# A change to a kernel

A Trainium2 kernel in raw Bass for eight cores. Each change is traced through the code before it is run; then its result is given, and at the end why.

## The inputs

From the reference program:

~~~python
D_MODEL = 1024
BATCH = 8
SEQ = 2048
DEPTH = 2
DEC_BATCH = 128
DEC_SEQ = 8
PAST_LEN = 16384
N_EVEN = (DEPTH + 1) // 2
N_ODD = DEPTH // 2
W_A = D_MODEL // 2
W_B = D_MODEL // 2
W_C = D_MODEL
CONV_A_WIDTH = 3
CONV_B_WIDTH = 31
POOL_WINDOWS = (2, 4, 8, 16)
N_POOL_GROUPS = len(POOL_WINDOWS)
POOL_GROUP = W_C // N_POOL_GROUPS
POOL_BUF = max(POOL_WINDOWS) - 1
PLE_DIM = 256
EVEN_SPLITS = (W_A, W_A, W_A, W_A, W_B, W_B, W_B)
IN_EVEN = sum(EVEN_SPLITS)
IN_ODD = 2 * W_C
EPS = 1e-6
def setup_inputs(seed: int = 0) -> dict:
    key = jax.random.key(seed)
    ks = jax.random.split(key, 24)
    f = jnp.float32
    n = lambda k, s, sc=1.0: (jax.random.normal(k, s, f) * sc).astype(f)
    return {
        "x_prompt": n(ks[0], (BATCH, SEQ, D_MODEL)),
        "x_sample": n(ks[1], (DEC_BATCH, DEC_SEQ, D_MODEL)),
        "state_conv_a": n(ks[2], (N_EVEN, DEC_BATCH, CONV_A_WIDTH - 1, W_A)),
        "state_conv_b": n(ks[3], (N_EVEN, DEC_BATCH, CONV_B_WIDTH - 1, W_B)),
        "state_pool": n(ks[4], (N_ODD, DEC_BATCH, POOL_BUF, W_C)),
        "p_prompt": n(ks[5], (DEPTH, BATCH, SEQ, PLE_DIM)),
        "p_sample": n(ks[6], (DEPTH, DEC_BATCH, DEC_SEQ, PLE_DIM)),
        "norm_g": 1.0 + n(ks[7], (DEPTH, D_MODEL), 0.02),
        "w_in_even": n(ks[8], (N_EVEN, D_MODEL, IN_EVEN), D_MODEL ** -0.5),
        "conv_a_w": n(ks[9], (N_EVEN, CONV_A_WIDTH, W_A), CONV_A_WIDTH ** -0.5),
        "conv_b_w": n(ks[10], (N_EVEN, CONV_B_WIDTH, W_B), CONV_B_WIDTH ** -0.5),
        "conv_b_bias": n(ks[11], (N_EVEN, W_B), 0.02),
        "ln_b_gamma": 1.0 + n(ks[12], (N_EVEN, W_B), 0.02),
        "ln_b_beta": n(ks[13], (N_EVEN, W_B), 0.02),
        "w_out_even": n(ks[14], (N_EVEN, W_A + W_B, D_MODEL), (W_A + W_B) ** -0.5),
        "w_in_odd": n(ks[15], (N_ODD, D_MODEL, IN_ODD), D_MODEL ** -0.5),
        "pool_map": n(ks[16], (N_ODD, N_POOL_GROUPS, POOL_GROUP, POOL_GROUP), POOL_GROUP ** -0.5),
        "pool_scale": 1.0 + n(ks[17], (N_ODD, W_C), 0.1),
        "w_out_odd": n(ks[18], (N_ODD, W_C, D_MODEL), W_C ** -0.5),
        "ple_proj": n(ks[19], (DEPTH, PLE_DIM, D_MODEL), PLE_DIM ** -0.5),
        "ple_gate": n(ks[20], (DEPTH, D_MODEL, D_MODEL), D_MODEL ** -0.5),
        "final_norm_g": 1.0 + n(ks[21], (D_MODEL,), 0.02),
    }
~~~

## The kernel

This version passes the check below. Parts that the changes do not touch are left out, as marked.

~~~python
import contextlib
import numpy as np
import concourse.bass as bass
import concourse.mybir as mybir
from concourse.bass_utils import run_bass_kernel_spmd
F32, BF16 = mybir.dt.float32, mybir.dt.bfloat16
ALU = mybir.AluOpType
AF = mybir.ActivationFunctionType
EPS = 1e-6
NCORES = 8
NSLOT = 4
GW = 612
PIECES = [("Fa0", 8), ("Fz0", 8), ("Fa1", 8), ("Fa2", 8), ("Fz1", 8), ("Fa3", 8)]
PIECES += [(f"A{half}{j}", 8) for j in range(4) for half in "ab"]
PIECES += [(f"O0{o}", 8) for o in range(4)] + [(f"G0{o}", 10) for o in range(4)]
PIECES += [(f"{n}{h * 2 + o}", k) for h in range(2) for n, k in (("U", 8), ("Z", 10)) for o in range(2)]
PIECES += [(f"O1{o}", 8) for o in range(4)] + [(f"G1{o}", 10) for o in range(4)]
CHUNKS = dict(PIECES)
OFFS = dict(zip([n for n, _ in PIECES], np.cumsum([0] + [128 * 256 * k for _, k in PIECES]).tolist()))
WTOTAL = sum(128 * 256 * k for _, k in PIECES)
class Unit:
    def __init__(self, kind, ti, npt):
        self.kind, self.ti = kind, ti
        self.S = kind == "S"
        self.T = 128 if self.S else 512
        self.first = not self.S and ti == 0
        self.last = self.S or ti == npt - 1
        self.odd = not self.S and ti % 2 == 1
        self.phase = 1 if self.S else ti // 2
    def v(self, ap):
        return ap.rearrange("p (s t) -> p s t", t=8) if self.S else ap
    def tap(self, ext, c, H, k):
        if not self.S:
            return ext[:, c, k:k + 512]
        L = H + 8
        return ext[:, c, 0:16 * L].rearrange("p (s l) -> p s l", l=L)[:, :, k:k + 8]
    def new(self, ext, c, H):
        return self.tap(ext, c, H, H)
def groups_of(it, un):
    st = it[0]
    if un.S:
        return {"N": 1, "F": 1, "C": 1, "A": 1, "ST": 1, "O": 1, "G": 2, "U": 1, "Z": 1, "M": 1}.get(st, 0)
    return {"N": 1, "F": 3, "C": 1, "A": 4, "ST": 2, "O": 1, "G": 2, "U4": 4, "U": 1, "Z": 1, "M": 1}.get(st, 0)
def master_plan(NPT):
    S = NPT
    P = [("P0", 0, 0)]
    def norm(u, i):
        return [("NR", u, (i, c)) for c in range(8)]
    def projections(order, after, lag=2):
        for k, f in enumerate(order):
            P.append(("F", *f))
            P.extend(after.get(f, []))
            if k >= lag:
                P.append(("C", *order[k - lag]))
    for t in range(NPT // 2):
        a, b = 2 * t, 2 * t + 1
        s = t == NPT // 2 - 1
        more = not s
        if t == 0:
            P += [("X", a, n) for n in range(4)] + [("N", a, 0)] + norm(a, 0)
            projections([(a, 0), (a, 1), (b, 0), (b, 1), (a, 2), (b, 2), (a, 3), (b, 3)],
                        {(a, 0): [("W4", 0, 0)] + [("X", b, n) for n in range(4)], (a, 1): [("N", b, 0)] + norm(b, 0)})
            P += [("C", a, 3), ("A", a, 0), ("C", b, 3), ("ST", a, 0), ("AD", a, 0), ("A", b, 0), ("ST", b, 0), ("AD", b, 0)]
            ys = [("Y", u, j) for u in (a, b) for j in range(4)]
            for j in range(1, 4):
                for u in (a, b):
                    n = 2 if j == 1 else 1
                    P += [("A", u, j)] + ys[:n] + [("AD", u, j)]
                    ys = ys[n:]
        else:
            projections([(u, j) for j in range(4) for u in (a, S)],
                        {(a, 0): [("N", a - 1, 2)] + norm(a - 2, 2) + [("SB", S, 0)], (a, 1): norm(a - 1, 2)})
            P += [("A", a, 0), ("C", a, 3), ("ST", a, 0), ("AD", a, 0), ("C", S, 3), ("ST", S, 0), ("A", S, 0), ("AD", S, 0)]
            P += [("X", b, n) for n in range(4)] + [("N", b, 0)] + norm(b, 0)
            projections([(b, j) for j in range(4)],
                        {(b, 1): [("Y", a, j) for j in range(4)], (b, 2): [("Y", S, j) for j in range(4)]})
            P += [("C", b, 2), ("A", a, 1), ("C", b, 3), ("AD", a, 1), ("A", S, 1), ("AD", S, 1), ("ST", b, 0)]
            P += [("A", b, 1), ("AD", b, 1), ("A", b, 0), ("Y", b, 0), ("AD", b, 0)]
            for j in range(2, 4):
                P += [("A", a, j), ("Y", b, j - 1), ("AD", a, j), ("A", S, j), ("AD", S, j), ("A", b, j)]
                P += ([("Y", b, 3)] if j == 3 else []) + [("AD", b, j)]
        group = (a, S, b) if s else (a, b)
        def block(st, l, h):
            out = []
            for u in group:
                out += [(st, u, (l, h))] if u == S else [(st, u, (l, c)) for c in range(4 * h, 4 * h + 4)]
            return out
        P += block("O", 0, 0) + block("O", 0, 1) + block("G", 0, 0)
        g = block("G", 0, 1)
        P += g[:-2] + [("N", a, 1)] + g[-2:] + ([("N", S, 1)] if s else [])
        P += [("UH", a, 0)] + norm(a, 1) + (norm(S, 1) if s else [])
        P += [("U4", a, 0), ("N", b, 1)] + norm(b, 1) + [("Z", a, c) for c in range(4)]
        P += [("UH", b, 0)] + [("PL", a, c) for c in range(4)]
        if s:
# ... lines 95 to 102 left out
        P += [("UH", b, 2)] + [("PL", a, c) for c in range(4, 8)]
        P += [("U", b, c) for c in range(4, 8)] + [("Z", a, c) for c in range(4, 8)]
        P += [("Z", S, 1), ("PL", S, 1)] if s else []
        P += [("UH", b, 3)] + [("PL", b, c) for c in range(4, 8)]
        P += [("M", a, c) for c in range(4, 8)]
        P += [("M", S, 1)] if s else []
        P += [("Z", b, c) for c in range(4, 8)] + [("M", b, c) for c in range(4, 8)]
        o = block("O", 1, 0) + block("O", 1, 1)
        if more:
            o[8:8] = [("X", a + 2, n) for n in range(2)]
            o += [("X", a + 2, n) for n in range(2, 4)] + [("X", S, n) for n in range(2)] + [("N", a + 2, 0), ("N", S, 0)]
        P += o + block("G", 1, 0)
        g = block("G", 1, 1)
        if more:
            nr = norm(a + 2, 0)
            P += g[:4] + g[4:5] + nr[0:2] + g[5:6] + nr[2:4] + [("N", a, 2)] + g[6:7] + nr[4:6] + g[7:8] + nr[6:8] + norm(S, 0)
# ... lines 119 to 122 left out
    st, u, i = it
# ... lines 124 to 151 left out
    st, u, i = it
# ... lines 153 to 187 left out
def build(NPT):
    S = NPT
    nc = bass.Bass("TRN2", target_bir_lowering=False)
    def din(name, shape):
        return nc.dram_tensor(name, list(shape), F32, kind="ExternalInput").ap()
    def dout(name, shape):
        return nc.dram_tensor(name, list(shape), F32, kind="ExternalOutput").ap()
# ... lines 195 to 198 left out
    PA = din("PA", [128, 4, 37]); PB = din("PB", [128, 8, 4]); w4 = din("w4", [128, 16, 8])
# ... lines 200 to 205 left out
    gscr = nc.dram_tensor("gscr", [NPT + 1, 4, 128 * GW], BF16).ap()
    es = contextlib.ExitStack()
    def sb(name, shape, dt=F32):
        return es.enter_context(nc.sbuf_tensor(name, list(shape), dt))
# ... lines 210 to 212 left out
    ycat2 = [sb(f"ycat{i}", [128, 8, 512], BF16) for i in range(2)]
    pT2 = [sb(f"pT{i}", [128, 2, 512], BF16) for i in range(2)]
    glu2 = [sb(f"glu{i}", [128, 4, GW], BF16) for i in range(2)]
    szb2 = sb("szb2", [128, 8, 512], BF16)
# ... lines 217 to 220 left out
    W4 = sb("W4", [128, 16, 8, 32], BF16)
# ... lines 222 to 237 left out
    glus = sb("glus", [128, 4, GW], BF16)
    cxes = sb("cxes", [128, 4, 160])
    ues = sb("ues", [128, 4, 368])
    gl32s = sb("gl32s", [128, 4, 128])
    lnms = sb("lnms", [128, 128]); rrs = sb("rrs", [128, 128])
    banks = [es.enter_context(nc.psum_tensor(f"bank{i}", [128, 512], F32)) for i in range(8)]
# ... lines 244 to 252 left out
    def bufs_of(u):
        b = Bufs()
        if u == S:
            b.hT, b.hbf, b.ycat, b.pT, b.szb = hTs, hbfs, ycats, pTs, szbs
            b.glu, b.cxe, b.ue, b.gl32, b.lnm, b.rr = glus, cxes, ues, gl32s[:], lnms, rrs
            b.sqx = ycats
        else:
            p, t = u % 2, u // 2
            b.hT = big[1] if p else big[2 * (t % 2)]
            b.hbf, b.ycat, b.pT, b.szb = hbf2[p], ycat2[p], pT2[p], szb2[:, 4 * p:4 * p + 4, :]
            b.glu, b.cxe, b.gl32, b.lnm, b.rr = glu2[p], cxe2[p], gl32, lnm2[p], rr2[p]
            b.ue = big[2 - 2 * (t % 2)][:, 4 * p:4 * p + 4, :]
            b.sqx = szb2 if u == 2 else b.ycat
        b.xb = b.ue
        b.lnr = b.rr
        b.xbb = b.ycat[:, 4:8, :]
        b.sq = b.ycat
        return b
    units = [Unit("P", t, NPT) for t in range(NPT)] + [Unit("S", NPT, NPT)]
    B = [bufs_of(u) for u in range(NPT + 1)]
    plan = master_plan(NPT)
    at_item = {it: n for n, it in enumerate(plan)}
    assert len(at_item) == len(plan)
    cawv = lambda j, k: pa[:, j, k:k + 1]
    biasv = lambda j: pa[:, j, 34:35]
# ... lines 278 to 281 left out
    def pieces_of(it):
        st, u, i = it
        t = units[u].phase
        if st == "F":
            t = (t, 1 if t and units[u].odd else 0)
            return [(t, f"Fa{i}"), (t, f"Fz{i // 2}")]
        if st == "A":
            t = (t, 1 if t and units[u].odd and i == 0 else 0)
            return [(t, f"Aa{i}"), (t, f"Ab{i}")]
        if st == "U4":
            return [(t, "U0"), (t, "U1")]
        two = lambda name, c: [(t, f"{name}{2 * c}"), (t, f"{name}{2 * c + 1}")] if u == S else [(t, f"{name}{c // 2}")]
        if st in ("U", "Z"):
            return two(st, i)
        if st == "M":
            return two("Z", i)
        if st in ("O", "G"):
            return two(f"{st}{i[0]}", i[1])
        return []
    first_group = {}
    ng = 0
    for it in plan:
        first_group[it] = ng
        ng += groups_of(it, units[it[1]])
    table = {}
    def count(kind, key, by=1):
        table.setdefault(kind, {})
        table[kind][key] = by * (len(table[kind]) + 1)
    for it in plan:
# ... lines 311 to 316 left out
    def at(kind, *key):
        return table[kind][key if len(key) > 1 else key[0]]
    def last_group(it):
        return first_group[it] + groups_of(it, units[it[1]]) - 1
    load_no, loads, first_use, wlast = {}, [], [], []
    for it in plan:
# ... lines 323 to 329 left out
    NL = len(loads)
    def loads_of(it):
        return [load_no[key] for key in pieces_of(it)]
    et_no, et_reader, c_no, c_item = {}, [], {}, []
    a_no, a_key, z_no, z_key, y_no, y_key = {}, [], {}, [], {}, []
    for it in plan:
        st, u, i = it
# ... lines 337 to 345 left out
        elif st == "A":
            a_no[(u, i)] = len(a_key); a_key.append((u, i))
        elif st == "Z":
            z_no[(u, i)] = len(z_key); z_key.append((u, i * 4 + 3) if u == S else (u, i))
    sp_plan, pool_plan = [], []
    issued = 0
    x4_at = {}
    for k, it in enumerate(c_item):
        place = at_item[("F", it[1], it[2])]
        if k >= 2:
            place = max(place, at_item[c_item[k - 2]])
        x4_at.setdefault(place, []).append((it[1], it[2]))
    for pos, it in enumerate(plan):
        st, u, i = it
        if st == "P0":
            sp_plan += [("x", 0, 0), ("PB",), ("x", 0, 1), ("cst",), ("w4",), ("x", 1, 0), ("x", 1, 1), ("PA",)]
        for n, use in enumerate(first_use):
            if use == it:
                upto = min(n + NSLOT, NL)
# ... lines 365 to 372 left out
            if i[0] == 0:
                pool_plan.append(("p", u, 1))
            elif u + 2 < S:
                pool_plan.append(("p", u + 2, 0))
        if st == "F":
            sp_plan.append(("g", u, i))
        for c in x4_at.get(pos, []):
            sp_plan.append(("x4", *c))
        if it == ("O", 0, (1, 0)):
            sp_plan += [("x", 2, 0), ("x", 2, 1)]
        if it == ("F", S, 2):
            sp_plan += [("x", 3, 0), ("x", 3, 1)]
        if st == "NR" and i[0] == 2:
            if u == S:
                sp_plan += [("y", S, 0)] if i[1] == 7 else []
            elif i[1] in (3, 7):
                sp_plan.append(("y", u, i[1] // 4))
        if it == ("F", S, 3):
# ... lines 391 to 393 left out
        if it in (("Y", S, 3), ("PL", S, 0)):
# ... lines 395 to 401 left out
    def dma_kind(d):
        if d[0] == "w":
            return f"ring{d[1] % NSLOT}", 1
        if d[0] in ("x", "y"):
            return (f"{d[0]}{d[1] % 2}{d[2]}" if d[1] != S else f"{d[0]}S"), 1
        if d[0] == "p":
            return "pS" if d[1] == S else f"p{d[1] % 2}", 1
        if d[0] in ("g", "x4"):
            return f"{d[0]}_{c_no[(d[1], d[2])] % 2}", 1
        if d[0] == "old":
            return "old", 2
        return d[0], 1
    dma_sem = {}
    for q, queue in (("sp", sp_plan), ("pool", pool_plan)):
        for d in queue:
# ... lines 417 to 421 left out
    sm = {kind: es.enter_context(nc.semaphore(f"s_{kind}")) for kind in table}
    class Waits:
        def __init__(self, e):
            self.e, self.seen = e, {}
        def wait_ge(self, kind, *key):
            v = at(kind, *key)
            if self.seen.get(kind, 0) < v:
                self.seen[kind] = v
                self.e.wait_ge(sm[kind], v)
        def landed(self, *d):
            kind = dma_sem[d]
            v = table[kind][d]
            if self.seen.get(kind, 0) < v:
                self.seen[kind] = v
                self.e.wait_ge(sm[kind], v)
    def conv_row(u):
        return GW if u == S else 544
    def cxi(un, j):
        return j if un.S else 0
    def slot_view(n):
        return ring[n % NSLOT][:, 0:256 * CHUNKS[loads[n][1]]].rearrange("p (k n) -> p k n", n=256)
    bank_free = {}
    for it in plan:
        st, u, i = it
        un = units[u]
# ... lines 447 to 478 left out
        elif st == "M":
            bank_free[g] = ("ym", (u, i * 4 + 3 if un.S else i))
    def bank(g):
        return banks[g % 8]
    def pe_program(pe):
        w = Waits(pe)
        def fresh(g):
            if g >= 8:
                kind, key = bank_free[g - 8]
                w.wait_ge(kind, *(key if isinstance(key, tuple) else (key,)))
            return bank(g)
        for it in plan:
            st, u, i = it
            un, b = units[u], B[u]
            T = un.T
# ... lines 494 to 496 left out
            if st == "N":
                bk = fresh(g)
                w.wait_ge("setup", 1)
                for c in range(8):
                    if i == 0:
                        w.wait_ge("sqx", u, c // (4 if un.S else 2))
                    else:
                        w.wait_ge("sqG", u, i - 1, c // (4 if un.S else 1))
                    src = b.sqx if i == 0 else b.sq
                    ins = pe.matmul(bk[:, 0:T], lhsT=onesb[:], rhs=src[:, c, 0:T], start=(c == 0), stop=(c == 7))
                ins.then_inc(sm["mm"], 1)
            elif st == "F":
                w.landed("w", wb[0])
# ... lines 510 to 513 left out
                if i == 0 and not un.S:
                    w.landed("w", wb[1])
                    for k in range(8):
                        w.wait_ge("nrm", u, 0, k)
                        for n, (wt, c0) in enumerate(cols):
                            ins = pe.matmul(outs[n], lhsT=wt[:, k, c0:c0 + 128], rhs=b.hbf[:, k, 0:T], start=(k == 0), stop=(k == 7))
                            if k == 7:
                                ins.then_inc(sm["mm"], 1)
                else:
                    for n, (wt, c0) in enumerate(cols):
# ... lines 524 to 528 left out
                        if not un.S or n == 2:
                            ins.then_inc(sm["mm"], 1)
            elif st == "C":
                bk = fresh(g)
# ... lines 533 to 535 left out
                for m in range(8):
                    for q in range(4):
# ... lines 538 to 543 left out
                        ins = pe.matmul(out, lhsT=W4[:, i * 4 + q, m, :], rhs=rhs, start=(m == 0), stop=(m == 7))
                ins.then_inc(sm["mm"], 1)
            elif st == "A":
                for n in range(4):
# ... lines 548 to 554 left out
                    if not un.S or n == 3:
                        ins.then_inc(sm["mm"], 1)
            elif st == "ST":
                bk = fresh(g)
                for j in range(4):
                    w.wait_ge("xbb", u, j)
                    ins = pe.matmul(bk[:, 0:T], lhsT=c512[:], rhs=b.xbb[:, j, 0:T], start=(j == 0), stop=(j == 3))
                if not un.S:
                    ins.then_inc(sm["mm"], 1)
                out = bk[:, 128:256] if un.S else fresh(g + 1)[:, 0:T]
                for j in range(4):
                    w.wait_ge("sqb", u, j)
                    ins = pe.matmul(out, lhsT=c512[:], rhs=b.ycat[:, j, 0:T], start=(j == 0), stop=(j == 3))
                ins.then_inc(sm["mm"], 1)
            elif st == "O":
                l, oc = i
                bk = fresh(g)
                for c in (range(4) if un.S else (oc % 2,)):
                    out = bk[:, c * 128:c * 128 + 128] if un.S else bk[:, 0:T]
                    w.landed("w", wb[c // 2])
                    for n, k in enumerate((4, 5, 6, 7, 0, 1, 2, 3) if l == 0 else range(8)):
                        if l == 0 and k < 4:
                            w.wait_ge("ya", u, k)
                        elif l == 0:
                            w.wait_ge("yb", u, k - 4)
                        else:
                            w.wait_ge("ym", u, k)
                        c0 = (c % 2) * 128
                        ins = pe.matmul(out, lhsT=wv[c // 2][:, k, c0:c0 + 128], rhs=b.ycat[:, k, 0:T], start=(n == 0), stop=(n == 7))
                ins.then_inc(sm["mm"], 1)
            elif st == "G":
                l, oc = i
                for part, (lo, hi) in enumerate(((0, 8), (8, 10))):
# ... lines 588 to 590 left out
                    for c in (range(4) if un.S else (oc % 2,)):
# ... lines 592 to 594 left out
                        for k in range(lo, hi):
# ... lines 596 to 600 left out
                            ins = pe.matmul(out, lhsT=wv[c // 2][:, k, c0:c0 + 128], rhs=rhs, start=(k == lo), stop=(k == hi - 1))
                    ins.then_inc(sm["mm"], 1)
            elif st == "U4":
                bks = [fresh(g + n) for n in range(4)]
                w.landed("w", wb[0])
                w.landed("w", wb[1])
                for k in range(8):
                    w.wait_ge("nrm", u, 1, k)
                    for n in range(4):
                        c0 = (n % 2) * 128
                        ins = pe.matmul(bks[n][:, 0:T], lhsT=wv[n // 2][:, k, c0:c0 + 128], rhs=b.hbf[:, k, 0:T], start=(k == 0), stop=(k == 7))
                        if k == 7:
                            ins.then_inc(sm["mm"], 1)
            elif st in ("U", "Z"):
                bk = fresh(g)
                for c in (range(4) if un.S else (i % 2,)):
# ... lines 617 to 619 left out
                    for k in range(8):
                        w.wait_ge("nrm", u, 1, k)
                        ins = pe.matmul(out, lhsT=wv[c // 2][:, k, c0:c0 + 128], rhs=b.hbf[:, k, 0:T], start=(k == 0), stop=(k == 7))
                ins.then_inc(sm["mm"], 1)
            elif st == "M":
                bk = fresh(g)
                for c in (range(i * 4, i * 4 + 4) if un.S else (i,)):
# ... lines 627 to 629 left out
                    for k2 in range(2):
# ... lines 631 to 634 left out
                        ins = pe.matmul(out, lhsT=wt[:, 8 + k2, hh * 128:(hh + 1) * 128], rhs=b.ycat[:, 2 * grp + k2, 0:T],
                                        start=(k2 == 0), stop=(k2 == 1))
                ins.then_inc(sm["mm"], 1)
    def act_program(act):
        w = Waits(act)
        now = None
        prev_rr = prev_rs = None
        def tables(name):
            nonlocal now
            if now != name:
                now = name
                act.preload_act_table_set(name)
        def et_free(it):
            n = et_no[it]
            if n >= 2:
                kind, key = et_reader[n - 2]
                w.wait_ge(kind, *key)
            return et[n % 2]
        def h_copy(u, l, c):
            b, un = B[u], units[u]
            w.wait_ge("hO", u, l, c)
            lo, hi = (c * 4, c * 4 + 4) if un.S else (c, c + 1)
            act.activation(out=b.hbf[:, lo:hi, 0:un.T], in_=b.hT[:, lo:hi, 0:un.T], func=AF.Copy).then_inc(sm["hbO"], 1)
        def square_gate(u, l, c):
            b, un = B[u], units[u]
            w.wait_ge("hG", u, l, c)
            lo, hi = (c * 4, c * 4 + 4) if un.S else (c, c + 1)
            act.activation(out=b.sq[:, lo:hi, 0:un.T], in_=b.hT[:, lo:hi, 0:un.T], func=AF.Square).then_inc(sm["sqG"], 1)
        tables("silu_and_others")
        for it in plan:
            st, u, i = it
            un, b = units[u], B[u]
            T = un.T
            g = first_group[it]
            if st == "X":
                per = 4 if un.S else 2
                w.landed("x", u, 0 if un.S else i // 2)
                if u == 3:
                    w.wait_ge("mm", first_group[("N", 1, 2)])
                act.activation(out=b.sqx[:, per * i:per * i + per, 0:T], in_=b.hT[:, per * i:per * i + per, 0:T], func=AF.Square).then_inc(sm["sqx"], 1)
            elif st == "N":
                tables("natural_log_exp_and_others")
                w.wait_ge("mm", g)
                if prev_rr:
                    w.wait_ge("rr", *prev_rr)
                act.activation(out=sdt[:, 0:T], in_=bank(g)[:, 0:T], func=AF.Ln, bias=EPS, scale=1.0 / 1024.0).then_inc(sm["ln"], 1)
                w.wait_ge("ln", u, i)
                rr = b.lnm if i == 2 else b.rr
# ... lines 683 to 686 left out
                elif u in (2, 3):
                    w.wait_ge("nrm", u - 2, 1, 7)
                act.activation(out=rr[:, 0:T], in_=sdt[:, 0:T], func=AF.Exp, scale=-0.5).then_inc(sm["rr"], 1)
                prev_rr = (u, i)
            elif st == "F":
# ... lines 692 to 694 left out
                e = et_free(it)
                act.activation(out=e[:, 0:T], in_=bank(g if un.S else g + 1)[:, o:o + T], func=AF.Tanh, scale=0.5).then_inc(sm["th"], 1)
                w.wait_ge("mm", last_group(it))
                o = 256 if un.S else 0
                act.activation(out=b.szb[:, i, 0:T], in_=bank(last_group(it))[:, o:o + T], func=AF.Silu).then_inc(sm["szb"], 1)
                if un.last and i == 3:
                    w.wait_ge("gl32", u, 3)
                    act.activation(out=b.gl32, in_=b.gl32, func=AF.Copy, scale=0.5).then_inc(sm["nb"], 1)
            elif st == "C":
                w.wait_ge("mm", g)
                if u == 2:
                    w.landed("y", 0, 0)
                    w.landed("y", 0, 1)
                act.activation(out=b.xb[:, i, 0:T], in_=bank(g)[:, 0:T], func=AF.Identity, bias=biasv(i)).then_inc(sm["xb"], 1)
                act.activation(out=b.ycat[:, i, 0:T], in_=bank(g)[:, 0:T], func=AF.Square, bias=biasv(i)).then_inc(sm["sqb"], 1)
            elif st == "ST":
                tables("natural_log_exp_and_others")
                w.wait_ge("mm", last_group(it))
                if u in (2, 3):
                    w.wait_ge("nrm", u - 2, 2, 7)
                act.activation(out=b.lnm[:, 0:T], in_=bank(g)[:, 0:T], func=AF.Copy).then_inc(sm["mean"], 1)
                w.wait_ge("var", u)
                w.wait_ge("rr", *prev_rr)
                if prev_rs is not None:
                    w.wait_ge("rs", prev_rs)
                act.activation(out=sdt[:, 0:T], in_=b.lnr[:, 0:T], func=AF.Ln).then_inc(sm["lln"], 1)
                w.wait_ge("lln", u)
                act.activation(out=b.lnr[:, 0:T], in_=sdt[:, 0:T], func=AF.Exp, scale=-0.5).then_inc(sm["rs"], 1)
                prev_rs = u
            elif st == "Y":
                tables("silu_and_others")
                w.wait_ge("xn", u, i)
                e = et_free(it)
                act.activation(out=e[:, 0:T], in_=xnt[y_no[it] % 2][:, 0:T], func=AF.Silu, bias=betv(i), scale=gamv(i)).then_inc(sm["sy"], 1)
            elif st == "A":
                tables("silu_and_others")
# ... lines 731 to 734 left out
                q = qt[n % 2]
                act.activation(out=q[:, 0:T], in_=bank(g)[:, 0:T], func=AF.Copy).then_inc(sm["cgs"], 1)
                w.wait_ge("mm", last_group(it))
                o = 384 if un.S else 0
                act.activation(out=qt[2 + n % 2][:, 0:T], in_=bank(last_group(it))[:, o:o + T], func=AF.Silu).then_inc(sm["sza"], 1)
                w.wait_ge("cx", u, i)
                act.activation(out=un.v(q[:, 0:T]), in_=un.tap(b.cxe, cxi(un, i), 2, 0), func=AF.Identity, scale=cawv(i, 0)).then_inc(sm["a0"], 1)
            elif st == "O":
                h_copy(u, *i)
            elif st == "G":
# ... lines 745 to 747 left out
                e = et_free(it)
                act.activation(out=e[:], in_=bank(g)[:], func=AF.Tanh, scale=0.5).then_inc(sm["gth"], 1)
                top = 1 if un.S else 7
                if oc:
# ... lines 752 to 754 left out
            elif st == "U4":
                for c in range(4):
                    w.wait_ge("mm", g + c)
                    act.activation(out=un.new(b.ue, c, 15), in_=bank(g + c)[:, 0:T], func=AF.Copy).then_inc(sm["ue"], 1)
            elif st == "U" and un.S:
                w.wait_ge("mm", g)
                w.landed("stp", i)
                dst = b.ue[:].rearrange("p c (s l) -> p c s l", l=23)[:, :, :, 15:23]
                act.activation(out=dst, in_=bank(g)[:].rearrange("p (c s t) -> p c s t", s=16, t=8), func=AF.Copy).then_inc(sm["ue"], 1)
                act.activation(out=npn[:, i * 4:i * 4 + 4, :].rearrange("p c t -> p (c t)"), in_=bank(g)[:], func=AF.Copy).then_inc(sm["npn"], 1)
            elif st == "U":
                w.wait_ge("mm", g)
# ... lines 767 to 772 left out
                else:
                    w.wait_ge("uh", u + 1, 0)
                act.activation(out=un.new(b.ue, i % 4, 15), in_=bank(g)[:, 0:T], func=AF.Copy).then_inc(sm["ue"], 1)
            elif st == "Z":
                tables("silu_and_others")
                w.wait_ge("mm", g)
                n = z_no[(u, i)]
                if n >= 8:
                    w.wait_ge("ym", *z_key[n - 8])
                act.activation(out=zst[n % 8], in_=bank(g)[:], func=AF.Silu).then_inc(sm["zs"], 1)
    def dve_program(dve):
        w = Waits(dve)
        def y_b(u, j):
            T = units[u].T
            b = B[u]
            w.wait_ge("sy", u, j)
            w.wait_ge("szb", u, j)
            dve.tensor_tensor(out=b.ycat[:, 4 + j, 0:T], in0=et[et_no[("Y", u, j)] % 2][:, 0:T], in1=b.szb[:, j, 0:T], op=ALU.mult).then_inc(sm["yb"], 1)
        def h_add(u, l, c, bk):
            b, un = B[u], units[u]
            lo, hi = (c * 4, c * 4 + 4) if un.S else (c, c + 1)
            h = b.hT[:, lo:hi, 0:un.T].rearrange("p c t -> p (c t)")
            dve.tensor_tensor(out=h, in0=bk[:], in1=h, op=ALU.add).then_inc(sm["hO"], 1)
        for it in plan:
            st, u, i = it
            un, b = units[u], B[u]
            T = un.T
            g = first_group[it]
            L = 16 * 23 if un.S else 15 + 512
            if st == "P0":
                dve.memset(onesb[:], 1.0).then_inc(sm["setup"], 1)
                dve.memset(c512[:], 1.0 / 512.0).then_inc(sm["setup"], 1)
                for p in range(2):
                    dve.memset(glu2[p][:, :, 0:30], 0.0)
                    dve.memset(glu2[p][:, :, 542:GW], 0.0)
                dve.memset(ha2[1][:], 0.0).then_inc(sm["setup"], 1)
                dve.memset(hu[:], 0.0).then_inc(sm["setup"], 1)
                dve.memset(glus[:, :, 608:GW], 0.0).then_inc(sm["setup"], 1)
                w.landed("PB")
            elif st == "W4":
# ... lines 813 to 819 left out
            elif st == "NR":
# ... lines 821 to 828 left out
                if n == 0 and u in (2, 3):
                    w.wait_ge("mm", last_group(("G", u - 2, (1, 7))))
                dst = (b.hT if n == 2 else b.hbf)[:, c, 0:T]
                rr = b.lnm if n == 2 else b.rr
                dve.scalar_tensor_tensor(out=dst, in0=b.hT[:, c, 0:T], scalar=gv(c, n), in1=rr[:, 0:T], op0=ALU.mult, op1=ALU.mult).then_inc(sm["nrm"], 1)
            elif st == "F":
                if not un.S and u:
                    if u >= 2:
                        w.landed("g", u - 2, i)
                    w.wait_ge("glu", u - 1, i)
                    dve.tensor_copy(out=b.glu[:, i, 0:30], in_=B[u - 1].glu[:, i, 512:542]).then_inc(sm["gh"], 1)
                    if u >= 2 and not un.odd:
                        w.landed("g", u - 2, i)
                w.wait_ge("th", u, i)
                w.wait_ge("szb", u, i) if un.S else w.wait_ge("mm", g)
                e = et[et_no[it] % 2]
# ... lines 845 to 857 left out
            elif st == "ST":
                w.wait_ge("mean", u)
                dve.tensor_tensor(out=dt_[0][:, 0:T], in0=b.lnm[:, 0:T], in1=b.lnm[:, 0:T], op=ALU.mult).then_inc(sm["m2"], 1)
                w.wait_ge("m2", u)
                w.wait_ge("mm", last_group(it))
                sqs = bank(g)[:, 128:256] if un.S else bank(g + 1)[:, 0:T]
                dve.scalar_tensor_tensor(out=b.lnr[:, 0:T], in0=sqs, scalar=EPS, in1=dt_[0][:, 0:T], op0=ALU.add, op1=ALU.subtract).then_inc(sm["var"], 1)
# ... lines 865 to 893 left out
            elif st == "AD":
# ... lines 895 to 904 left out
                                         op0=ALU.mult, op1=ALU.add).then_inc(sm["a2"], 1)
                w.wait_ge("a2", u, i)
                w.wait_ge("mm", last_group(("A", u, i)) if un.S else ga + 2)
                dve.tensor_tensor(out=dt_[1][:, 0:T], in0=pg, in1=dt_[3][:, 0:T], op=ALU.mult).then_inc(sm["a3"], 1)
                w.wait_ge("a3", u, i)
                w.wait_ge("sza", u, i)
                w.wait_ge("mm", last_group(("ST", u, 0)))
                dve.tensor_tensor(out=b.ycat[:, i, 0:T], in0=dt_[1][:, 0:T], in1=qt[2 + n % 2][:, 0:T], op=ALU.mult).then_inc(sm["ya"], 1)
                if un.S and i == 3:
                    dve.tensor_copy(out=nas, in_=b.cxe[:].rearrange("p j (s l) -> p j s l", l=10)[:, :, :, 8:10]).then_inc(sm["nas"], 1)
            elif st == "O":
                w.wait_ge("mm", g)
                h_add(u, *i, bank(g))
            elif st == "G":
# ... lines 919 to 921 left out
                d = dt_[et_no[it] % 2]
                dve.scalar_tensor_tensor(out=d[:, 0:512], in0=et[et_no[it] % 2][:], scalar=1.0, in1=bank(g + 1)[:], op0=ALU.add, op1=ALU.mult).then_inc(sm["gt"], 1)
                w.wait_ge("gt", u, l, oc)
                w.wait_ge("hbO", u, l, oc)
# ... lines 926 to 928 left out
            elif st == "PL":
                for c in (range(i * 4, i * 4 + 4) if un.S else (i,)):
# ... lines 931 to 933 left out
                    if not un.S:
                        w.wait_ge("uh", u, (2 if un.odd else 1) if c >= 4 else 0)
                    cur, lo = b.ue[:, c % 4, :], 0
                    for lvl in range(grp + 1):
# ... lines 938 to 949 left out
                    if un.first:
                        f1 = dt_[0] if grp else dt_[1]
                        dve.tensor_tensor(out=f1[:, 0:16], in0=cur[:, 15:31], in1=cnt_t[:, grp * 16:(grp + 1) * 16], op=ALU.mult).then_inc(sm["fx"], 1)
                        w.wait_ge("fx", u, c, 0)
                        dve.tensor_tensor(out=b.ycat[:, c, 0:16], in0=f1[:, 0:16], in1=b.ue[:, c % 4, 15:31], op=ALU.subtract).then_inc(sm["fx"], 1)
                        w.wait_ge("fx", u, c, 1)
            elif st == "M":
                w.wait_ge("mm", g if un.S else first_group[("M", u, i | 1)])
                w.wait_ge("zs", u, i)
                z = zst[z_no[(u, i)] % 8]
                for c in (range(i * 4, i * 4 + 4) if un.S else (i,)):
                    o = (c % 4) * 128 if un.S else 0
                    dve.scalar_tensor_tensor(out=b.ycat[:, c, 0:T], in0=bank(g)[:, o:o + T], scalar=pscv(c), in1=z[:, o:o + T], op0=ALU.mult, op1=ALU.mult).then_inc(sm["ym"], 1)
            elif st == "UH":
                h = (i // 2 if un.odd else i) * 4
# ... lines 965 to 974 left out
    def issue(e, w, d):
# ... lines 976 to 981 left out
            e.dma_start(out=pb[:], in_=PB).then_inc(sem, 16)
        elif d[0] == "w4":
            e.dma_start(out=w4h[:], in_=w4).then_inc(sem, 16)
        elif d[0] == "sta":
            e.dma_start(out=cxes[:], in_=sta).then_inc(sem, 16)
        elif d[0] == "stb":
            e.dma_start(out=stage, in_=stb).then_inc(sem, 16)
        elif d[0] == "stp":
            if d[1] == 0:
                w.wait_ge("xc", S, 3)
            else:
                w.wait_ge("yp", S, 3)
            e.dma_start(out=ues[:], in_=stp[:, d[1] * 4:d[1] * 4 + 4, :]).then_inc(sem, 16)
        elif d[0] == "w":
            n = d[1]
            name = loads[n][1]
            size = 256 * CHUNKS[name]
            if n >= NSLOT:
                w.wait_ge("mm", wlast[n - NSLOT])
            if n == 2:
                w.landed("x", 0, 1)
            src = wts[OFFS[name]:OFFS[name] + 128 * size].rearrange("(p n) -> p n", p=128)
            e.dma_start(out=ring[n % NSLOT][:, 0:size], in_=src).then_inc(sem, 16)
        elif d[0] == "x":
            u, h = d[1], d[2]
            if u == S:
                e.dma_start(out=hTs[:], in_=xs).then_inc(sem, 16)
# ... lines 1009 to 1023 left out
        elif d[0] == "p":
# ... lines 1025 to 1027 left out
            else:
                if l:
                    w.wait_ge("mm", last_group(("G", u, (0, 7))))
                elif u >= 2:
                    w.wait_ge("mm", last_group(("G", u - 2, (1, 7))))
                e.dma_start(out=pT2[u % 2][:], in_=pp[u][:, 2 * l:2 * l + 2, :]).then_inc(sem, 16)
        elif d[0] == "g":
# ... lines 1035 to 1042 left out
        elif d[0] == "x4":
            u, j = d[1], d[2]
            n = c_no[(u, j)]
            if n >= 2:
                w.wait_ge("mm", first_group[c_item[n - 2]])
            w.landed("g", u, j)
            size = 4 * conv_row(u)
# ... lines 1050 to 1073 left out
    def pool_program(pool):
        w = Waits(pool)
        for d in pool_plan:
            issue(pool, w, d)
    def sp_program(sp):
        w = Waits(sp)
        for d in sp_plan:
            issue(sp, w, d)
        for kind in table:
            if kind.endswith("_sp") or kind.endswith("_pool"):
                sp.wait_ge(sm[kind], max(table[kind].values()))
    block = es.enter_context(nc.Block())
    @block.tensor
    def _(e):
        pe_program(e)
    @block.scalar
    def _(e):
        act_program(e)
    @block.vector
    def _(e):
        dve_program(e)
    @block.gpsimd
    def _(e):
        pool_program(e)
    @block.sync
    def _(e):
        sp_program(e)
    es.close()
    return nc
def make_consts():
    c = np.zeros((128, 96), np.float32)
    for g, w in enumerate((2, 4, 8, 16)):
        c[:, g * 16:(g + 1) * 16] = (1.0 / np.minimum(np.arange(16) + 1, w)).astype(np.float32)[None, :]
    c[np.arange(128), 64 + np.arange(128) % 32] = 1.0
    return c
def chunked(a):
    return a.reshape(-1, 128, a.shape[-1]).transpose(1, 0, 2)
SHUFFLE = np.arange(128).reshape(4, 32).T.reshape(-1)
UNSHUFFLE = np.argsort(SHUFFLE)
# ... lines 1113 to 1129 left out
def core_inputs(i, NPT, wts, x_prompt, x_sample, state_conv_a, state_conv_b, state_pool, p_prompt, p_sample,
# ... lines 1131 to 1134 left out
    PA = np.concatenate([conv_a_w[0], conv_b_w[0], conv_b_bias, ln_b_gamma, ln_b_beta], axis=0)
    PB = np.concatenate([norm_g, pool_scale, final_norm_g[None, :]], axis=0)
# ... lines 1137 to 1139 left out
    def ext(st, new, width):
        s, r, ft = st.shape
        out = np.zeros((128, ft // 128, width), np.float32)
        e = np.zeros((128, ft // 128, s, r + new), np.float32)
        e[:, :, :, 0:r] = st.reshape(s, r, ft // 128, 128).transpose(3, 2, 0, 1)
        out[:, :, 0:s * (r + new)] = e.reshape(128, ft // 128, s * (r + new))
        return out
# ... lines 1147 to 1157 left out
_NC_CACHE = {}
def kernel(**inputs):
    inputs = {k: np.asarray(v) for k, v in inputs.items()}
    NPT = inputs["x_prompt"].shape[1] // 512
# ... lines 1162 to 1167 left out
    R = res.results
    def rows(a, per):
        c = a.shape[1]
        return a.reshape(128, c, -1, per).transpose(2, 3, 1, 0).reshape(-1, per, c * 128)
# ... lines 1172 to 1182 left out
~~~

## The check

Each version is built for the chip and then run in the instruction-level simulator with its race detector on. The run must end, and the outputs must be finite and agree with the reference within bounds. A version can fail by a data race, a semaphore race, a deadlock, NaN or inf, wrong values, a read of memory that it has not written, or a refusal by the build. The simulator fills memory that was never written with NaN and refuses most reads of bytes that still belong to an earlier tile.

## Change 1, to the kernel above

~~~diff
--- before.py
+++ after.py
@@ -46,46 +46,41 @@
     P = [("P0", 0, 0)]
     def norm(u, i):
         return [("NR", u, (i, c)) for c in range(8)]
-    def projections(order, after, lag=2):
-        for k, f in enumerate(order):
-            P.append(("F", *f))
-            P.extend(after.get(f, []))
-            if k >= lag:
-                P.append(("C", *order[k - lag]))
+    def ys(u, *js):
+        return [("Y", u, j) for j in js]
+    def A(u, j):
+        return [("A", u, j), ("AD", u, j)]
+    def seq(text, **unit):
+        out = []
+        for word in text.split():
+            st, u, j = word[:-2], unit[word[-2]], int(word[-1])
+            out += A(u, j) if st == "A" else [(st, u, j)]
+        return out
     for t in range(NPT // 2):
         a, b = 2 * t, 2 * t + 1
         s = t == NPT // 2 - 1
         more = not s
         if t == 0:
+            q = lambda text: seq(text, a=a, b=b)
             P += [("X", a, n) for n in range(4)] + [("N", a, 0)] + norm(a, 0)
-            projections([(a, 0), (a, 1), (b, 0), (b, 1), (a, 2), (b, 2), (a, 3), (b, 3)],
-                        {(a, 0): [("W4", 0, 0)] + [("X", b, n) for n in range(4)], (a, 1): [("N", b, 0)] + norm(b, 0)})
-            P += [("C", a, 3), ("A", a, 0), ("C", b, 3), ("ST", a, 0), ("AD", a, 0), ("A", b, 0), ("ST", b, 0), ("AD", b, 0)]
-            ys = [("Y", u, j) for u in (a, b) for j in range(4)]
-            for j in range(1, 4):
-                for u in (a, b):
-                    n = 2 if j == 1 else 1
-                    P += [("A", u, j)] + ys[:n] + [("AD", u, j)]
-                    ys = ys[n:]
+            P += q("Fa0") + [("W4", 0, 0)] + [("X", b, n) for n in range(4)] + q("Fa1 XCa0") + [("N", b, 0)] + norm(b, 0)
+            P += q("Fb0 XCa1 Fb1 Aa0 Ca0 XCb0 Ab0 Ca1 XCb1 Fa2 Cb0 Fb2 Cb1 XCa2 Fa3 XCb2 Fb3 Ca2 XCa3 Aa1 Cb2 XCb3 Ab1 Ca3 Aa2 Cb3")
+            P += [("ST", a, 0), ("ST", b, 0)] + q("Ab2") + ys(a, 0) + q("Aa3") + ys(a, 1, 2) + q("Ab3") + ys(a, 3) + ys(b, 0, 1, 2, 3)
         else:
-            projections([(u, j) for j in range(4) for u in (a, S)],
-                        {(a, 0): [("N", a - 1, 2)] + norm(a - 2, 2) + [("SB", S, 0)], (a, 1): norm(a - 1, 2)})
-            P += [("A", a, 0), ("C", a, 3), ("ST", a, 0), ("AD", a, 0), ("C", S, 3), ("ST", S, 0), ("A", S, 0), ("AD", S, 0)]
-            P += [("X", b, n) for n in range(4)] + [("N", b, 0)] + norm(b, 0)
-            projections([(b, j) for j in range(4)],
-                        {(b, 1): [("Y", a, j) for j in range(4)], (b, 2): [("Y", S, j) for j in range(4)]})
-            P += [("C", b, 2), ("A", a, 1), ("C", b, 3), ("AD", a, 1), ("A", S, 1), ("AD", S, 1), ("ST", b, 0)]
-            P += [("A", b, 1), ("AD", b, 1), ("A", b, 0), ("Y", b, 0), ("AD", b, 0)]
-            for j in range(2, 4):
-                P += [("A", a, j), ("Y", b, j - 1), ("AD", a, j), ("A", S, j), ("AD", S, j), ("A", b, j)]
-                P += ([("Y", b, 3)] if j == 3 else []) + [("AD", b, j)]
+            q = lambda text: seq(text, a=a, b=b, S=S)
+            P += q("Fa0") + [("N", a - 1, 2)] + norm(a - 2, 2) + q("FS0 Fa1") + norm(a - 1, 2)
+            P += q("XCa0 FS1 XCS0 Aa0 Ca0 XCa1 AS0 CS0 XCS1") + [("XL", b, 0)] + q("Fa2 Ca1 FS2 CS1 Fa3 XCa2 FS3 XCS2")
+            P += [("X", b, n) for n in range(4)] + q("Aa1") + [("N", b, 0)] + q("Ca2") + norm(b, 0) + q("XCa3 AS1 CS2 XCS3")
+            P += q("Fb0 Ca3 Fb1 XCb0 CS3 XCb1") + [("ST", a, 0), ("ST", S, 0)] + q("Ab0 Cb0") + ys(a, 0, 1) + q("Aa2") + ys(a, 2, 3)
+            P += q("AS2 Cb1") + ys(S, 0, 1) + q("Ab2") + ys(S, 2, 3) + q("Fb2 Fb3 XCb2 XCb3 Ab1 Aa3 Cb2 AS3 Cb3") + [("ST", b, 0)]
+            P += q("Ab3") + ys(b, 0, 1, 2, 3)
         group = (a, S, b) if s else (a, b)
         def block(st, l, h):
             out = []
             for u in group:
                 out += [(st, u, (l, h))] if u == S else [(st, u, (l, c)) for c in range(4 * h, 4 * h + 4)]
             return out
-        P += block("O", 0, 0) + block("O", 0, 1) + block("G", 0, 0)
+        P += block("O", 0, 0) + block("O", 0, 1) + ([("SB", S, 0)] if more else []) + block("G", 0, 0)
         g = block("G", 0, 1)
         P += g[:-2] + [("N", a, 1)] + g[-2:] + ([("N", S, 1)] if s else [])
         P += [("UH", a, 0)] + norm(a, 1) + (norm(S, 1) if s else [])
@@ -106,10 +101,11 @@
         P += [("UH", b, 3)] + [("PL", b, c) for c in range(4, 8)]
         P += [("M", a, c) for c in range(4, 8)]
         P += [("M", S, 1)] if s else []
-        P += [("Z", b, c) for c in range(4, 8)] + [("M", b, c) for c in range(4, 8)]
         o = block("O", 1, 0) + block("O", 1, 1)
+        P += [("Z", b, c) for c in range(4, 8)] + o[:4] + [("M", b, c) for c in range(4, 8)]
+        o = o[4:]
         if more:
-            o[8:8] = [("X", a + 2, n) for n in range(2)]
+            o[4:4] = [("X", a + 2, n) for n in range(2)]
             o += [("X", a + 2, n) for n in range(2, 4)] + [("X", S, n) for n in range(2)] + [("N", a + 2, 0), ("N", S, 0)]
         P += o + block("G", 1, 0)
         g = block("G", 1, 1)
@@ -267,6 +263,10 @@
         b.lnr = b.rr
         b.xbb = b.ycat[:, 4:8, :]
         b.sq = b.ycat
+        if u == 0:
+            b.sqc = ues.bitcast(BF16)[:].rearrange("p a b -> p (a b)")[:, 0:2048].rearrange("p (j t) -> p j t", t=512)
+        else:
+            b.sqc = glus if u == S else glu2[1 - u % 2]
         return b
     units = [Unit("P", t, NPT) for t in range(NPT)] + [Unit("S", NPT, NPT)]
     B = [bufs_of(u) for u in range(NPT + 1)]
@@ -286,7 +286,7 @@
             t = (t, 1 if t and units[u].odd else 0)
             return [(t, f"Fa{i}"), (t, f"Fz{i // 2}")]
         if st == "A":
-            t = (t, 1 if t and units[u].odd and i == 0 else 0)
+            t = (t, 1 if t and units[u].odd and i < 2 else 0)
             return [(t, f"Aa{i}"), (t, f"Ab{i}")]
         if st == "U4":
             return [(t, "U0"), (t, "U1")]
@@ -349,13 +349,7 @@
             z_no[(u, i)] = len(z_key); z_key.append((u, i * 4 + 3) if u == S else (u, i))
     sp_plan, pool_plan = [], []
     issued = 0
-    x4_at = {}
-    for k, it in enumerate(c_item):
-        place = at_item[("F", it[1], it[2])]
-        if k >= 2:
-            place = max(place, at_item[c_item[k - 2]])
-        x4_at.setdefault(place, []).append((it[1], it[2]))
-    for pos, it in enumerate(plan):
+    for it in plan:
         st, u, i = it
         if st == "P0":
             sp_plan += [("x", 0, 0), ("PB",), ("x", 0, 1), ("cst",), ("w4",), ("x", 1, 0), ("x", 1, 1), ("PA",)]
@@ -376,12 +370,12 @@
                 pool_plan.append(("p", u + 2, 0))
         if st == "F":
             sp_plan.append(("g", u, i))
-        for c in x4_at.get(pos, []):
-            sp_plan.append(("x4", *c))
+        if st == "XC":
+            sp_plan.append(("x4", u, i))
         if it == ("O", 0, (1, 0)):
             sp_plan += [("x", 2, 0), ("x", 2, 1)]
-        if it == ("F", S, 2):
-            sp_plan += [("x", 3, 0), ("x", 3, 1)]
+        if st == "XL":
+            sp_plan += [("x", u, 0), ("x", u, 1)]
         if st == "NR" and i[0] == 2:
             if u == S:
                 sp_plan += [("y", S, 0)] if i[1] == 7 else []
@@ -407,7 +401,7 @@
         if d[0] == "p":
             return "pS" if d[1] == S else f"p{d[1] % 2}", 1
         if d[0] in ("g", "x4"):
-            return f"{d[0]}_{c_no[(d[1], d[2])] % 2}", 1
+            return f"{d[0]}_{c_no[(d[1], d[2])] % (4 if d[0] == 'g' else 2)}", 1
         if d[0] == "old":
             return "old", 2
         return d[0], 1
@@ -564,7 +558,7 @@
                 out = bk[:, 128:256] if un.S else fresh(g + 1)[:, 0:T]
                 for j in range(4):
                     w.wait_ge("sqb", u, j)
-                    ins = pe.matmul(out, lhsT=c512[:], rhs=b.ycat[:, j, 0:T], start=(j == 0), stop=(j == 3))
+                    ins = pe.matmul(out, lhsT=c512[:], rhs=b.sqc[:, j, 0:T], start=(j == 0), stop=(j == 3))
                 ins.then_inc(sm["mm"], 1)
             elif st == "O":
                 l, oc = i
@@ -572,7 +566,7 @@
                 for c in (range(4) if un.S else (oc % 2,)):
                     out = bk[:, c * 128:c * 128 + 128] if un.S else bk[:, 0:T]
                     w.landed("w", wb[c // 2])
-                    for n, k in enumerate((4, 5, 6, 7, 0, 1, 2, 3) if l == 0 else range(8)):
+                    for n, k in enumerate(range(8)):
                         if l == 0 and k < 4:
                             w.wait_ge("ya", u, k)
                         elif l == 0:
@@ -660,7 +654,7 @@
             w.wait_ge("hG", u, l, c)
             lo, hi = (c * 4, c * 4 + 4) if un.S else (c, c + 1)
             act.activation(out=b.sq[:, lo:hi, 0:un.T], in_=b.hT[:, lo:hi, 0:un.T], func=AF.Square).then_inc(sm["sqG"], 1)
-        tables("silu_and_others")
+        tables("natural_log_exp_and_others")
         for it in plan:
             st, u, i = it
             un, b = units[u], B[u]
@@ -706,7 +700,9 @@
                     w.landed("y", 0, 0)
                     w.landed("y", 0, 1)
                 act.activation(out=b.xb[:, i, 0:T], in_=bank(g)[:, 0:T], func=AF.Identity, bias=biasv(i)).then_inc(sm["xb"], 1)
-                act.activation(out=b.ycat[:, i, 0:T], in_=bank(g)[:, 0:T], func=AF.Square, bias=biasv(i)).then_inc(sm["sqb"], 1)
+                if u:
+                    w.landed("g", u if un.S else u - 1, i)
+                act.activation(out=b.sqc[:, i, 0:T], in_=bank(g)[:, 0:T], func=AF.Square, bias=biasv(i)).then_inc(sm["sqb"], 1)
             elif st == "ST":
                 tables("natural_log_exp_and_others")
                 w.wait_ge("mm", last_group(it))
@@ -835,6 +831,7 @@
                 if not un.S and u:
                     if u >= 2:
                         w.landed("g", u - 2, i)
+                        w.wait_ge("mm", last_group(("ST", u - 1, 0)))
                     w.wait_ge("glu", u - 1, i)
                     dve.tensor_copy(out=b.glu[:, i, 0:30], in_=B[u - 1].glu[:, i, 512:542]).then_inc(sm["gh"], 1)
                     if u >= 2 and not un.odd:
@@ -908,7 +905,6 @@
                 dve.tensor_tensor(out=dt_[1][:, 0:T], in0=pg, in1=dt_[3][:, 0:T], op=ALU.mult).then_inc(sm["a3"], 1)
                 w.wait_ge("a3", u, i)
                 w.wait_ge("sza", u, i)
-                w.wait_ge("mm", last_group(("ST", u, 0)))
                 dve.tensor_tensor(out=b.ycat[:, i, 0:T], in0=dt_[1][:, 0:T], in1=qt[2 + n % 2][:, 0:T], op=ALU.mult).then_inc(sm["ya"], 1)
                 if un.S and i == 3:
                     dve.tensor_copy(out=nas, in_=b.cxe[:].rearrange("p j (s l) -> p j s l", l=10)[:, :, :, 8:10]).then_inc(sm["nas"], 1)
@@ -985,6 +981,7 @@
         elif d[0] == "sta":
             e.dma_start(out=cxes[:], in_=sta).then_inc(sem, 16)
         elif d[0] == "stb":
+            w.wait_ge("mm", last_group(("ST", 0, 0)))
             e.dma_start(out=stage, in_=stb).then_inc(sem, 16)
         elif d[0] == "stp":
             if d[1] == 0:
@@ -998,8 +995,8 @@
             size = 256 * CHUNKS[name]
             if n >= NSLOT:
                 w.wait_ge("mm", wlast[n - NSLOT])
-            if n == 2:
-                w.landed("x", 0, 1)
+            if n in (0, 1):
+                w.landed("x", 0, n)
             src = wts[OFFS[name]:OFFS[name] + 128 * size].rearrange("(p n) -> p n", p=128)
             e.dma_start(out=ring[n % NSLOT][:, 0:size], in_=src).then_inc(sem, 16)
         elif d[0] == "x":
~~~

### Trace

1. The diff, hunk by hunk.
 - `master_plan`: `projections` is replaced by word strings; new items `XC`, `XL`; `A`/`AD` become adjacent; `ST`, `Y`, `SB` move.
 - Late plan: four of unit a's second-layer `O` items go before the last `M` items of b.
 - `bufs_of`: new `sqc`. Unit 0 uses bf16 bytes of `ues`, S uses `glus`, the others use the opposite-parity `glu2`.
 - `pieces_of`: odd units reload `A0` and `A1` in phase 1.
 - Queues: `x4` follows `XC`, `x` of unit 3 follows `XL`; `g` gets four semaphores instead of two.
 - PE: ST squares come from `sqc`; the `O` matmul order becomes 0..7.
 - ACT: first table set changes; `C` squares go to `sqc` after `landed("g", ...)`.
 - DVE: `F` gains a wait on `mm` of `("ST", u - 1, 0)`; `AD` loses its wait on `mm` of its own ST.
 - DMA: `stb` waits for ST of unit 0; weight loads 0 and 1 wait for `x(0,0)` and `x(0,1)`.

2. Size and type of `sqc`. `ues` is 4*368 fp32 = 5888 bytes per partition, or 2944 bf16; 2048 are taken. Each `glu2` row has GW = 612 columns and the squares take 0..511. The matmul reads bf16 from SBUF, as it did from `ycat`. No space is added and nothing overruns.

3. Does `sqc` of unit 1 spoil the halo that unit 1 copies from `glu2[0]`? That copy reads `B[u - 1].glu[:, i, 512:542]`; squares stop at column 511. The bulk of unit 0's row must already be in DRAM, and `w.landed("g", u if un.S else u - 1, i)` waits for exactly that DMA. For S, `g(S, i)` reads `glus` row i, and the same line covers it. The overwrite is closed for the square's writer.

4. Who rewrites `glu2[1 - u % 2]` while ST still reads the squares? For unit 1's squares in `glu2[0]` the next writer is DVE's F of unit 2, and the new `w.wait_ge("mm", last_group(("ST", u - 1, 0)))` names ST of unit 1. In the plan ST of unit 1 stands in t = 0, before any F of unit 2. That instance can be met.

5. The removed wait in `AD`: it protected squares in `ycat` 0..3, which now live in `sqc`. `xbb` is `ycat[:, 4:8]`, while `AD` writes `ycat[:, i]`, i < 4. The last earlier readers of rows 0..3 are N matmuls, and DVE has passed their `rr` through NR before. Removal is harmless for these bytes.

6. Weight ring at t = 0. Load order by first use: Fa0, Fz0, Fa1, Aa0, Ab0, Fa2, Fz1, Fa3, Aa1, Ab1. Ab0 is load 4, slot 0, and needs Fa0's last reader, item F b0, which precedes A a0. Fa2 (load 5, slot 1) needs F b1 done, again earlier. Fa3 (load 7, slot 3) needs Aa0's last reader, A b0, which precedes F a3. The ring makes progress here. The loop body that fills `loads` is partly left out, so the order is taken from its names.

7. The same new DVE wait for unit 3, with NPT = 2048/512 = 4, t = 1, a = 2, b = 3, S = 4. The plan reads `q("Fb0 Ca3 Fb1 XCb0 CS3 XCb1") + [("ST", a, 0), ("ST", S, 0)]`. F of unit 3 has u = 3 >= 2, so DVE at item F(3,0) waits for `mm` of `last_group(("ST", 2, 0))`. ST of unit 2 comes later in the plan. Can PE reach and finish it while DVE stands still?

8. Groups, with x the first group of F(3,0): `groups_of` gives F 3, C 1, ST 2, and 0 for XC. F(3,0) holds x..x+2; C(2,3) x+3; F(3,1) x+4..x+6; C(S,3) x+7; ST(2,0) x+8 and x+9. PE executes in that order, and `mm` for ST is reached only at x+9.

9. First obstacle: ST needs bank (x+8) % 8, which is the bank of group x. `fresh(g)` waits on `bank_free[g - 8]`, that is, on the reader of group x. That group's consumer is DVE: in F it executes `w.wait_ge("mm", g)` for a prompt unit, while ACT reads only `g + 1` and `last_group(it)`. The glu product therefore runs in DVE's F(3,0), after the new wait. The `bank_free` entry for F is on a left-out line, but a correct one must name that DVE read. So ST(2,0) waits for DVE's F(3,0), and F(3,0) waits for ST(2,0).

10. Is there perhaps a second, independent tie? ST loops `w.wait_ge("xbb", u, j)` for j = 0..3. ACT's C branch is printed in full and writes `xb` and `sqb` only; GpSimd's program issues DMAs only. `xbb` is thus produced by DVE, in lines left out after F. For j = 3 its source `xb(2,3)` follows C(2,3), behind F(3,0) in the plan that DVE walks in order. DVE cannot get there, so this also closes a cycle.

11. Could some other increment satisfy the wait? `mm` is incremented only by PE in group order, and the waited value is ST's own last group. PE stops at x+8 at the latest, one or more short. The Trainium skill's overview says engines run independent instruction streams that synchronise only through semaphores, so nothing else releases DVE. The cycle is on every schedule. Lines 119 to 122 could in principle end `master_plan` otherwise, but the verdict rests on the printed order.

12. Remaining places. The four `g` semaphores keep successive transfers apart, each wait using a full count, as the DMA page asks. `stb` waits for ST of unit 0; its queue position is left out, so nothing is concluded from it. `O` in order 0..7 has per-row `ya`/`yb` waits. The `x(0, n)` waits for loads 0 and 1 follow x transfers placed at P0. The moved `O` of unit a waits `ym(u, k)` for all k, and the `M` items of a precede it.

13. Forecast: no earlier printed place yields a certain fault in t = 0. In t = 1, DVE should stop at F(3,0), PE at ST(2,0), and ACT, SP and GpSimd behind them. The run is expected to hang there whatever the timing.

Verdict before the run: it deadlocks (chance of passing: 4 in 100).

### Result

The version deadlocked.

~~~text
DeadlockException: Deadlock detected!
simulate(): machine quiescent with 5 timeline(s) still parked — deadlock:
  Core 0: PE waits for DVE, DVE waits for PE.
  Core 0: PE is stuck at I-2810 (EventSemaphore, just before kernel.py:555): s_gl32 (Sem146) is 4 and must be >= 5. DVE I-7109 (TensorScalarPtr, kernel.py:846) would add 1, but comes 5 instructions after I-7104, where DVE is stuck; 3 more instructions would add to it.
  Core 0: DVE is stuck at I-7104 (EventSemaphore, just before kernel.py:836): s_mm (Sem150) is 261 and must be >= 263. PE I-2818 (Matmult, kernel.py:555) would add 1, but comes 8 instructions after I-2810, where PE is stuck; 208 more instructions would add to it.
  Core 0: ACT is stuck at I-5651 (EventSemaphore, just before kernel.py:711): s_mm (Sem150) is 261 and must be >= 263. PE I-2818 (Matmult, kernel.py:555) would add 1, but comes 8 instructions after I-2810, where PE is stuck; 208 more instructions would add to it.
  Core 0: PL is stuck at I-8055 (EventSemaphore, just before kernel.py:1001): s_mm (Sem150) is 261 and must be >= 268. PE I-2818 (Matmult, kernel.py:555) would add 1, but comes 8 instructions after I-2810, where PE is stuck; 208 more instructions would add to it.
  Core 0: SP is stuck at I-8223 (EventSemaphore, just before kernel.py:1039): s_glu (Sem107) is 16 and must be >= 17. DVE I-7108 (TensorScalarPtr, kernel.py:842) would add 1, but comes 4 instructions after I-7104, where DVE is stuck; 3 more instructions would add to it.
~~~

## Trying a fix

Steps 7 to 9 found this cycle: DVE in F(3,0) needs s_mm 263, the end of ST(2,0), while PE at 261 needs s_gl32 5 from that F. Its wait protects unit 2's squares in glu2[1], so a repair must order C(2,3) and ST(2,0) before F(3,0).

~~~diff
--- before.py
+++ after.py
@@ -72,5 +72,5 @@
             P += q("XCa0 FS1 XCS0 Aa0 Ca0 XCa1 AS0 CS0 XCS1") + [("XL", b, 0)] + q("Fa2 Ca1 FS2 CS1 Fa3 XCa2 FS3 XCS2")
             P += [("X", b, n) for n in range(4)] + q("Aa1") + [("N", b, 0)] + q("Ca2") + norm(b, 0) + q("XCa3 AS1 CS2 XCS3")
-            P += q("Fb0 Ca3 Fb1 XCb0 CS3 XCb1") + [("ST", a, 0), ("ST", S, 0)] + q("Ab0 Cb0") + ys(a, 0, 1) + q("Aa2") + ys(a, 2, 3)
+            P += q("Ca3") + [("ST", a, 0)] + q("Fb0 Fb1 XCb0 CS3 XCb1") + [("ST", S, 0)] + q("Ab0 Cb0") + ys(a, 0, 1) + q("Aa2") + ys(a, 2, 3)
             P += q("AS2 Cb1") + ys(S, 0, 1) + q("Ab2") + ys(S, 2, 3) + q("Fb2 Fb3 XCb2 XCb3 Ab1 Aa3 Cb2 AS3 Cb3") + [("ST", b, 0)]
             P += q("Ab3") + ys(b, 0, 1, 2, 3)
~~~

ST(2,0) now precedes F(3,0), so the retained DVE wait names earlier work, and the squares are read before either F(3,0) or F(3,1) overwrites their rows. XCa3 already precedes Ca3. The orders of C, XC, F and the weight loads stay unchanged. Groups take other banks, but bank_free is rebuilt from the plan. The main risk is a later fault in t = 1 that the deadlock hid, perhaps among the Y and et waits on left-out lines. Chance of passing: 77 in 100.

The patched version passed the check.

The pass confirms that the run ends without a race and with agreeing values; the patched version was not run on a chip. It cures the fault by moving C(2,3) and ST(2,0) ahead. The cause's "a repair must order" is too strong: other storage for unit 2's squares would also break the cycle. Given up is the overlap of F(3,0) and F(3,1) matmuls with the work up to ST(2,0). No other place to mend shows.

## Why change 1 failed

The code decides: a wait must be met by something that is not behind it. Before the change the squares lay in `ycat` rows 0..3 and `AD` waited for its own unit's ST, which the plan always put first. A chip would hang too, since unsatisfiable semaphore waits are a hang cause in the Trainium skill's hang page.

The trace in hindsight. The forecast was right, by the real cause. Steps 7 to 9 decided it, and step 8's count agrees with the message.

One detail in step 9 is false: `bank_free` "must name that DVE read", the glu product. The message shows PE waiting on `s_gl32`, which I-7109 adds to, after the glu instruction I-7108. The cycle is the same.

That entry was a left-out line, as was the writer of `xbb` in step 10; the result settles the first. PE stopped at the bank wait, ahead of the `xbb` wait, so no run showed step 10's second cycle. The patched version puts C(2,3) ahead of F(3,0), which removes that one as well.

To carry over. When a change puts a unit's scratch in a neighbour's buffer and guards the reuse with a wait, check that nothing the awaited item needs, its data and its PSUM bank included, comes only after that wait on the waiting engine. An awaited item that precedes the waiting one in a plan that every engine walks in order is the simple way to get this; a later one is safe only if it and all work before it on its engine need nothing from behind the wait.
